# A change to a kernel

A Trainium2 kernel in Tile. Each change is traced through the code before it is run; then its result is given, and at the end why.

## The inputs

From the reference program:

~~~python
D_MODEL = 1024
BATCH = 1
SEQ = 1024
DEPTH = 1
DEC_BATCH = 8
DEC_SEQ = 4
PAST_LEN = 8192
PAGE_SIZE = 128
MLSTM_WIDTH = D_MODEL // 2
MLSTM_HEADS = 4
MLSTM_DH = MLSTM_WIDTH // MLSTM_HEADS
MLSTM_CHUNK = 64
SGU_WIDTH = D_MODEL // 4
SGU_HEADS = 4
SGU_DH = SGU_WIDTH // SGU_HEADS
SGU_CHUNK = 128
POOL_WIDTH = D_MODEL - MLSTM_WIDTH - SGU_WIDTH
POOL_WINDOWS = (2, 4, 8, 16)
POOL_GROUPS = len(POOL_WINDOWS)
POOL_DG = POOL_WIDTH // POOL_GROUPS
POOL_BUF = max(POOL_WINDOWS) - 1
PEER_HEADS = 8
PEER_NKEYS = 128
PEER_EXPERTS = PEER_NKEYS ** 2
PEER_TOPK = 16
PEER_DQ = 256
PEER_DK = PEER_DQ // 2
PEER_BLOCK = 128
ALPHA = (2 * DEPTH) ** 0.25
BETA = (8 * DEPTH) ** -0.25
LN_EPS = 1e-5
IN_COLS = 4 * MLSTM_WIDTH + 2 * MLSTM_HEADS + 2 * SGU_WIDTH + POOL_WIDTH
IN_SPLITS = [int(s) for s in np.cumsum([MLSTM_WIDTH] * 4 + [2 * MLSTM_HEADS] + [SGU_WIDTH] * 2 + [POOL_WIDTH])[:-1]]
kernel_name = 'hymba_mlstm_sgu_pool_peer_deepnorm_step'
~~~

The reference program's inputs, by name, type and shape:

~~~text
x_prompt: float32 [1, 1024, 1024]
x_sample: float32 [8, 4, 1024]
state_mlstm_C: float32 [1, 8, 4, 128, 128]
state_mlstm_n: float32 [1, 8, 4, 128]
state_mlstm_m: float32 [1, 8, 4]
state_pool: float32 [1, 8, 15, 256]
c_prompt: float32 [1, 1024]
c_sample: float32 [8, 1024]
w_ada: float32 [1, 1024, 6144]
b_ada: float32 [1, 6144]
w_in: float32 [1, 1024, 2824]
b_gate: float32 [1, 8]
mh_g: float32 [1, 512]
sgu_g: float32 [1, 256]
sgu_b: float32 [1, 256]
w_s: float32 [1, 4, 128, 128]
b_s: float32 [1, 4, 128]
w_pool: float32 [1, 4, 64, 64]
pool_scale: float32 [1, 256]
w_o: float32 [1, 1024, 1024]
ln1_g: float32 [1, 1024]
ln1_b: float32 [1, 1024]
w_pq: float32 [1, 1024, 2048]
peer_keys: float32 [1, 8, 2, 128, 128]
peer_u: float32 [1, 16384, 1024]
peer_v: float32 [1, 16384, 1024]
ln2_g: float32 [1, 1024]
ln2_b: float32 [1, 1024]
~~~

## The kernel

This version passes the check below. Parts that the changes do not touch are left out, as marked.

~~~python
from contextlib import ExitStack
import concourse.bass as bass
import concourse.tile as tile
from concourse import mybir
from concourse._compat import with_exitstack
F32 = mybir.dt.float32
F16 = mybir.dt.float16
BF16 = mybir.dt.bfloat16
I32 = mybir.dt.int32
U32 = mybir.dt.uint32
U16 = mybir.dt.uint16
AF = mybir.ActivationFunctionType
ALU = mybir.AluOpType
AX = mybir.AxisListType
P = 128
D = 1024
KD = D // P
NT = 8
NS = 32
NB = 8
H = 4
DH = 128
EPS = 1e-5
ALPHA = 2.0 ** 0.25
FAR = 1.0e4
LOW = -3.0e38
BUFS = {"ws": 3, "x": 2, "s": 6, "h": 8, "w": 3, "t": 4, D: 1, D // 2: 2}
LAG = 4
AHEAD = {}
AHEAD_U, AHEAD_V, AHEAD_F = 500, 500, 4000
PHASES = (
    (None, {"g_main": 1.0, "g_even": 0.7, "g_odd": 0.7, "g_mixed": 0.5, "g_routed": 0.5, "g_gather": 0.7}),
    (("routed", 0), {"g_main": 1.0, "g_even": 0.6, "g_odd": 0.6, "g_mixed": 0.6, "g_routed": 0.6, "g_gather": 0.5}),
    ("build", {"g_gates": 0.7, "g_even": 0.5, "g_odd": 0.5, "g_mixed": 0.5, "g_routed": 0.5, "g_gather": 0.7}),
    ("late", {"g_gather": 0.8}),
)
NROW = 7
MB = 2.78
GATHERED = (0, 1, 6, 7, NT)
DENSE = (2, 3, 4, 5)
PASSES = [0, 1], [2, 3, 4, 5, 6, 7, 8]
FRONT = [0, 1], [2, 3], [4, 5], [6]
BACK = [7, NT],
ND = len(DENSE) * P
TB = 32
BB = 16
NL = 6
GROUP = 4
SW, SU, SV, SG_, SC = 2.0 ** 8, 2.0 ** 8, 2.0 ** 6, 2.0 ** 12, 0.25
CANDS = [(j, 16 // (j + 1)) for j in range(16)]
NCAND = sum(n for _, n in CANDS)
def _cand_blocks():
    blocks, o, j = [], 0, 0
    while j < 16:
        w = 16 // (j + 1)
        n = 1
        while j + n < 16 and 16 // (j + n + 1) == w:
            n += 1
        blocks.append((j, n, w, o))
        o += n * w
        j += n
    return blocks
@with_exitstack
def kernel_body(ctx: ExitStack, tc: tile.TileContext, A, O):
    nc = tc.nc
    mm, tr = nc.tensor.matmul, nc.tensor.transpose
    V, S = nc.vector, nc.scalar
    small = ctx.enter_context(tc.tile_pool(name="small", bufs=1))
    dram = ctx.enter_context(tc.tile_pool(name="dram", bufs=1, space=bass.MemoryType.DRAM))
    psum = ctx.enter_context(tc.tile_pool(name="psum", bufs=1, space=bass.MemoryType.PSUM))
    class Scope:
        def __init__(self, name, side=None):
            self.cm = tc.tile_pool(name=name, bufs=1, side=side)
            self.pool = self.cm.__enter__()
        def close(self):
            self.cm.__exit__(None, None, None)
        def tile(self, name, shape, dtype=F32, bufs=1, tag=None):
            return self.pool.tile(list(shape), dtype, name=name, tag=tag or name, bufs=bufs)
    cur = {"front": Scope("front"), "proj": Scope("proj"), "rows": Scope("rows", "right")}
    def fin(name, n=D):
        if "fin" in cur:
            return cur["fin"].tile(name, (P, n), F32, BUFS[n], f"fin{n}")
        return xslab(name, (P, n)) if n == D else stream(name, (P, n))
    def run(*parts):
        busy = [0.0, 0.0, 0.0]
        parts = [[0.0, i, g, None] for i, g in enumerate(parts)]
        now = 0.0
        late = False
        while parts:
            if "late" in ready and not late:
                late = True
                now = max(busy)
                for x in parts:
                    x[0] = now
            p = min(x for x in parts if x[3] is None or x[3] in ready)
            if p[3] is not None:
                p[0], p[3] = max(p[0], now), None
            now = p[0]
            ahead = AHEAD.get(p[2].__name__, 0)
            tc.cur_priority -= ahead
            c = next(p[2], "end")
            tc.cur_priority += ahead
            if c == "end":
                parts.remove(p)
            elif c[0] == "wait":
                p[3] = c[1]
            else:
                end = now
                for e in range(3):
                    if c[e]:
                        busy[e] = max(busy[e], now) + c[e]
                        end = max(end, busy[e])
                p[0] += (end - now) * next(w for k, w in reversed(PHASES) if k is None or k in ready).get(p[2].__name__, 1.0)
    def xslab(name, shape=(P, D), dtype=F32):
        return cur["front"].tile(name, shape, dtype, BUFS["x"], "x")
    def slab(name, shape=(P, D), dtype=F32):
        return cur["front"].tile(name, shape, dtype, BUFS["s"], "s")
    def stream(name, shape=(P, D)):
        return cur["front"].tile(name, shape, F32, BUFS["ws"], "ws")
    def half(name, shape=(P, 528), dtype=F32):
        return cur["front"].tile(name, shape, dtype, BUFS["h"], "h")
    W = {}
    def bank(name, shape=(P, 512)):
        return psum.tile(list(shape), F32, name=name, tag="f", bufs=6)
    def keep(name, shape, dtype=F32, bufs=1):
        return small.tile(list(shape), dtype, name=name, tag=name, bufs=bufs)
    def work(name, shape, dtype=F32, bufs=1):
        return cur["front"].tile(name, shape, dtype, bufs)
    def load(name, src, dtype=F32, alloc=None):
        t = (alloc or work)(name, src.shape, dtype)
        nc.sync.dma_start(t, src)
        return t
    ada_d = dram.tile([9, 6 * D], F32, name="ada_d")
    ycat_d = dram.tile([NT + 1, P, KD, P], F32, name="ycat_d")
    G_d = dram.tile([ND // TB, P, P, TB], F32, name="G_d")
    qkvo_d = dram.tile([NT + 1, P, 4, 512], F32, name="qkvo_d")
    xd_d = dram.tile([len(DENSE), P, 2, KD, P], F16, name="xd_d")
    x1_d = dram.tile([NT + 1, P, D], F32, name="x1_d")
    x2_d = dram.tile([NT + 1, P, D], F32, name="x2_d")
    SH2, G1, SC2, G2 = 2048, 3072, 4096, 5120
    cT = half("cT", (P, KD, 32))
    nc.sync.dma_start(cT, A["cT"])
    ident = load("ident", A["ident"], alloc=keep)
    ce = half("ce", (P, KD, 32))
    S.activation(ce, cT, AF.Exp, scale=-1.0)
    V.tensor_scalar(ce, ce, 1.0, None, op0=ALU.add)
    V.reciprocal(ce, ce)
    V.tensor_mul(cT, cT, ce)
    adaT = work("adaT", [P, 4, 4, 9])
    GB = keep("GB", [P, 2, KD])
    held = {}
    def g_ada(bi):
        cols = [c0 + e for c0 in ((0, 1024), (3072, 2048), (4096, 5120))[bi] for e in (0, 512)]
        ps = bank("ps_ada")
        ab = held[bi] = stream("adab", (P, 512))
        for q in range(4):
            nc.sync.dma_start(ab[32 * q:32 * q + 32, :], A["b_ada"][0:1, cols[q]:cols[q] + 512].to_broadcast([32, 512]))
        if bi == 2:
            gb = stream("ln1", (P, 2, 512))
            for e, nm in enumerate(("ln1_g", "ln1_b")):
                for q in range(2):
                    nc.sync.dma_start(gb[32 * q:32 * q + 32, e, :], A[nm][0:1, q * 512:q * 512 + 512].to_broadcast([32, 512]))
        for k in range(KD):
            w = []
            for j in range(2):
                s = slab("wada")
                nc.sync.dma_start(s, A["w_ada"][k * P:(k + 1) * P, cols[2 * j]:cols[2 * j] + 1024])
                w.append(s)
            for q in range(4):
                mm(ps[32 * q:32 * q + 32, :], lhsT=cT[:, k, :], rhs=w[q // 2][:, (q % 2) * 512:(q % 2) * 512 + 512],
                   start=(k == 0), stop=(k == KD - 1), skip_group_check=True)
            yield 1.2, 0, 1.05 * MB
        V.tensor_add(ab, ps, ab)
        def by_channel(b):
            pt = bank("ps_adaT", (P, 4, P))
            for j in range(4):
                tr(pt[:, j, :], b[:, j * P:(j + 1) * P], ident)
            return pt
        if bi == 0:
            V.tensor_scalar(ab[64:128, :], ab[64:128, :], 1.0, None, op0=ALU.add)
            S.activation(adaT, by_channel(ab).rearrange("p j (q c) -> p j q c", q=4)[:, :, :, 0:9], AF.Copy)
        elif bi == 2:
            sc, sh = ab[0:64, :], held[1][0:64, :]
            V.tensor_scalar(sc, sc, 1.0, None, op0=ALU.add)
            V.tensor_mul(gb[0:64, 1, :], gb[0:64, 1, :], sc)
            V.tensor_add(sh, sh, gb[0:64, 1, :])
            V.tensor_mul(sc, sc, gb[0:64, 0, :])
            for e, b in enumerate((ab, held[1])):
                pt = by_channel(b)
                for q in range(2):
                    V.tensor_copy(GB[:, e, 4 * q:4 * q + 4], pt[:, :, 32 * q])
                for q in range(4):
                    c0 = (2 - e) * 2048 + q * 512
                    nc.sync.dma_start(ada_d[0:9, c0:c0 + 512], b[32 * q:32 * q + 9, :])
            held.clear()
        ready.add(("ada", bi))
        yield 0.6, 0.6, 0
    def load_block(c0, w=512, split=True):
        kk = 2048 // w
        r = [[], []] if split else [[]]
        for i in range(0, KD, kk):
            if not split:
                u = cur["proj"].tile("w", (P, kk, w), F32, BUFS["w"])
                nc.sync.dma_start(u, A["w_in"][i * P:(i + kk) * P, c0:c0 + w].rearrange("(k p) c -> p k c", p=P))
                r[0] += [u[:, k, :] for k in range(kk)]
                continue
            u = cur["proj"].tile("w", (P, 2, kk, w), F16, BUFS["w"])
            for j in range(0, kk, kk // 2):
                f = slab("wf", (P, kk // 2, w))
                k0 = (i + j) * P
                nc.sync.dma_start(f, A["w_in"][k0:k0 + kk // 2 * P, c0:c0 + w].rearrange("(k p) c -> p k c", p=P))
                h = u[:, 0, j:j + kk // 2, :]
                S.activation(h, f, AF.Copy, scale=SW)
                V.scalar_tensor_tensor(out=u[:, 1, j:j + kk // 2, :], in0=f, scalar=SW, in1=h, op0=ALU.mult, op1=ALU.subtract)
            for e in range(2):
                r[e] += [u[:, e, k, :] for k in range(kk)]
        return r
    def product(out, t, w, cs=None):
        n = NS if t == NT else P
        ps = ((0, 0),) if len(w) == 1 else ((0, 0), (0, 1), (1, 0))
        for i, (a, b) in enumerate(ps):
            for k in range(KD):
                x = X_[t][a][:, k, :n]
                y = w[b][k] if cs is None else w[b][k][:, cs]
                mm(out, lhsT=x if cs is None else y, rhs=y if cs is None else x, start=(i + k == 0),
                   stop=(i == len(ps) - 1 and k == KD - 1))
    C = {}
    def load_consts():
        W["g"] = load("w_g", A["w_g"])
        for nm in ("bgT", "cmask", "cmask_s", "id4", "mhgT", "mneg_s", "keep_s", "bmask_s"):
            C[nm] = load(nm, A[nm])
        ones = C["ones"] = work("ones4", [4, P])
        V.memset(ones, 1.0)
        o1 = C["ones1"] = work("ones1", [P, 1])
        V.memset(o1, 1.0)
        V.memset(Cst, 0.0)
    def load_mix_consts():
        mt = cur["proj"].tile
        C["band"] = load("band", A["band0"], alloc=mt)
        for nm in ("bandp", "band_s", "bandb_s", "psT", "wpool", "wsT", "wsT_s"):
            C[nm] = load(nm, A[nm], alloc=mt)
        for nm in ("sgu_g", "sgu_b"):
            C[nm] = mt(nm, [P, 256])
            nc.sync.dma_start(C[nm], A[nm].to_broadcast([P, 256]))
        for nm, n in (("wsT", P), ("wsT_s", NS)):
            nc.gpsimd.affine_select(out=C[nm], in_=C[nm], pattern=[[0, 4], [1, n]], compare_op=ALU.is_ge, fill=0.0,
                                    base=0, channel_multiplier=-1)
        for nm, n in (("bs", P), ("bs_s", NS)):
            b = C[nm] = mt(nm, [P, 2, n])
            for e in range(2):
                for c in range(2):
                    nc.sync.dma_start(b[64 * e:64 * e + 64, c, :], A[nm][2 * c + e:2 * c + e + 1, :].to_broadcast([64, n]))
    Cst = work("Cst", [P, H, 132])
    m_prev = {}
    pin = {}
    Y_ = {}
    top = {}
    ready = set()
    X_ = {}
    def modulated(t):
        n = NS if t == NT else P
        X = xslab("X", (P, KD, n))
        if t < NT:
            nc.sync.dma_start(X, A["xT"][t])
            for k in range(KD):
                S.activation(X[:, k, :], X[:, k, :], AF.Identity, scale=adaT[:, k % 4, 2 + k // 4, 0:1],
                             bias=adaT[:, k % 4, k // 4, 0:1])
        else:
            nc.sync.dma_start(X, A["xT_s"])
            for k in range(KD):
                x3 = X[:, k, :].rearrange("p (b i) -> p b i", b=NB)
                for a, op in ((1, ALU.mult), (0, ALU.add)):
                    V.tensor_tensor(out=x3, in0=x3,
                                    in1=adaT[:, k % 4, 2 * a + k // 4, 1:9].unsqueeze(2).to_broadcast([P, NB, 4]), op=op)
        pg = bank("pg", (P, 8))
        for k in range(KD):
            mm(pg[:n, :], lhsT=X[:, k, :n], rhs=W["g"][:, k, :], start=(k == 0), stop=(k == KD - 1))
        S.activation(gates[:n, t, :], pg[:n, :], AF.Copy)
        X_[t] = [X]
        if t not in PASSES[0]:
            d = cur["proj"].tile(f"X{t}", (P, 2, KD, n), F16)
            X_[t] = [d[:, 0], d[:, 1]]
            S.activation(d[:, 0], X, AF.Copy)
            V.tensor_sub(d[:, 1], X, d[:, 0])
    def rstd_of(mv, n, g, eps=EPS):
        v = mv[:n, :, 1]
        ve = keep("ve", [P, 4], bufs=2)[:n, :g]
        y = keep("vy", [P, 4], bufs=2)[:n, :g]
        y2 = keep("vy2", [P, 4], bufs=2)[:n, :g]
        V.tensor_scalar(ve, v, eps, None, op0=ALU.add)
        V.tensor_scalar(y.bitcast(I32), ve.bitcast(I32), 1, None, op0=ALU.arith_shift_right)
        V.tensor_scalar(y.bitcast(I32), y.bitcast(I32), -1.0, float(0x5F3759DF), op0=ALU.mult, op1=ALU.add)
        for i in range(4):
            V.tensor_mul(y2, y, y)
            V.tensor_mul(y2, y2, ve)
            V.tensor_scalar(y2, y2, -0.5, 1.5, op0=ALU.mult, op1=ALU.add)
            V.tensor_mul(v if i == 3 else y, y, y2)
    def heads(a):
        return a.rearrange("p (h c) -> p h c", h=H)
    def g_proj(t, j, w):
        n = NS if t == NT else P
        f = 1.0 if t in PASSES[0] else 1.0 / SW
        d = half("QKVO"[j]) if t == 0 else cur["proj"].tile("out", (P, 512), F32, 2)
        b = bank("pj")
        dh, bh = heads(d[:, 0:512]), heads(b)
        if j < 2:
            for h in range(H):
                product(bh[:, h, :n], t, w, slice(h * P, h * P + P))
            S.activation(dh[:, :, :n], bh[:, :, :n], AF.Copy, scale=f * DH ** -0.5 if j == 0 else f)
        else:
            product(b[:n], t, w)
            if j == 2 and t == 0:
                d4 = heads(d)
                V.memset(d4[:, :, 128:129], 1.0)
                S.activation(d4[:, :, 0:128], bh, AF.Copy)
            elif j == 2:
                S.activation(d[:n], b[:n], AF.Copy, scale=f)
            else:
                d3 = d[:n, 0:512]
                S.activation(d3, b[:n], AF.Exp, scale=-f)
                S.activation(d3, d3, AF.Ln, bias=1.0)
                S.activation(d3, d3, AF.Exp, scale=-1.0)
        if t == 0:
            held[j, "qkvo"] = d
# ... lines 325 to 332 left out
    def g_rec(t):
# ... lines 334 to 339 left out
        L = n // nb
        if t == 0:
            qT, kT, VT, SG = (held.pop((j, "qkvo")) for j in range(4))
            VT = heads(VT)
# ... lines 344 to 355 left out
        R = work("rows", [4, 6, P], bufs=1)
        ri, lf, rb, ra, rm, t0 = (R[:, i, :n] for i in range(6))
        RT = work("rowsT", [4, 4, P], bufs=1)
# ... lines 359 to 409 left out
        TT = work("TT", [P, 4, 4], bufs=2)
# ... lines 411 to 414 left out
        WP = half("WP", (P, H, P))
# ... lines 416 to 429 left out
        KW = half("KW", (P, 512))
# ... lines 431 to 433 left out
        HN = half("HN", (P, H, 132))
# ... lines 435 to 469 left out
        if t > 0:
            SG = half("SG")
            nc.sync.dma_start(SG[:n, 0:512], qkvo_d[t, :n, 3, :])
        SG = SG[:n, 0:512]
# ... lines 474 to 493 left out
        Y = y_tile(t, 0)
# ... lines 495 to 500 left out
    def y_tile(t, h):
        if t == 0:
            if t not in Y_:
                Y_[t] = slab("Y", (P, KD, P))
            return Y_[t][:, 4 * h:4 * h + 4, :]
        return half("YA", (P, 4, P)) if h == 0 else heads(cur["proj"].tile("out", (P, 512), F32, 2))
    def y_done(t, h, Y):
        n = NS if t == NT else P
        if t > 0:
            nc.sync.dma_start(ycat_d[t, :, 4 * h:4 * h + 4, :n], Y[:, :, :n])
        ready.add(("y", t, h))
    def g_mixers(t, wvp, wu):
# ... lines 513 to 521 left out
        VN = mt("VN", [P, 4, 64])
# ... lines 523 to 541 left out
        US = mt("US", [P, 2, P])
# ... lines 543 to 567 left out
        PL = mt("PL", [P, 2, P])
        S.activation(PL[:, :, :n], pp[:, :, :n], AF.Copy)
        yield 1.0, 0, 0
        Y = y_tile(t, 1)
# ... lines 572 to 579 left out
        py = bank("py", (P, 2, P))
# ... lines 581 to 587 left out
    def g_state_s(qT, KW, VT, TT, HN, dg):
# ... lines 589 to 597 left out
        for h in range(H):
            CT = xslab("CT_s", (P, NB, P))
# ... lines 600 to 638 left out
    def bc_row(name, col, t, alloc=slab, n=D):
        s = alloc(name)
        if t < NT:
            nc.sync.dma_start(s[:, 0:n], ada_d[0:1, col:col + n].to_broadcast([P, n]))
        else:
            for i in range(4):
                nc.sync.dma_start(s[i:NS:4, 0:n], ada_d[1:9, col:col + n])
        return s
    def par_row(name, c):
        s = fin(name, c.stop - c.start)
        nc.sync.dma_start(s, A[name][:, c].to_broadcast([P, c.stop - c.start]))
        return s
    blocks = _cand_blocks()
    rk = half("rank", (P, 2, 256))
# ... lines 653 to 657 left out
    def ln_rows(z, n):
        st = keep("st", [P, 4, 6], bufs=2)
        mv = keep("mv", [P, 4, 2], bufs=2)
        for e in range(2):
            V.bn_stats(st[:n, e, :], z[:n, e * 512:e * 512 + 512])
        V.bn_aggr(mv[:n, 0, :], st[:n, 0:2, :])
        rstd_of(mv[:, 0:1, :], n, 1)
        V.tensor_scalar(z[:n], z[:n], mv[:n, 0, 0:1], mv[:n, 0, 1:2], op0=ALU.subtract, op1=ALU.mult)
    def g_mix(ts):
        ns = {t: NS if t == NT else P for t in ts}
        py, z = {}, {}
# ... lines 669 to 690 left out
        for t in ts:
# ... lines 692 to 699 left out
            if t < NT:
                x2T = X2[t] = slab("x2T", (P, KD, P))
                for e in range(2):
                    pt = bank("pt", (P, 4, P))
                    for j in range(4):
                        k = 4 * e + j
                        tr(pt[:, j, :], z[t][:, k * P:(k + 1) * P], ident)
                        S.activation(x2T[:, k, :], pt[:, j, :], AF.Identity, scale=GB[:, 0, k:k + 1], bias=GB[:, 1, k:k + 1])
                yield 1.8, 0, 0
            if t in DENSE:
# ... lines 710 to 716 left out
            if t == NT:
                x2T = X2[t] = slab("x2T", (P, KD, P))
                for e in range(2):
                    pt = bank("pt", (P, 4, P))
                    for j in range(4):
                        k = 4 * e + j
                        tr(pt[:, j, :n], z[t][:n, k * P:(k + 1) * P], ident[:n, :n])
                    S.activation(x2T[:, 4 * e:4 * e + 4, :n], pt[:, :, :n], AF.Copy)
                yield 1.8, 0, 0
    def g_route(ts, early=False):
# ... lines 727 to 770 left out
    def g_choice(ts, early=False):
        for t in ts:
# ... lines 773 to 776 left out
            G = top[t][2][:, 1]
# ... lines 778 to 784 left out
    def g_select(t, n, h0, nh):
        TV, TI, rt = top[t]
        a0, a1 = 2 * h0, 2 * (h0 + nh)
        CA = work("CA", [P, 4, NCAND])[:n]
# ... lines 789 to 798 left out
        TF = work("TF", [P, 8, 16], F16)[:n]
        DI = work("DI", [P, 8, 16], F16)[:n]
# ... lines 801 to 803 left out
        PR = slab("PR", (P, 8, 16, 16), F16)[:n]
        S.activation(PR, DI.unsqueeze(3).to_broadcast([n, 8, 16, 16]), AF.Copy)
        yield 0, 1.7, 0
        PV = work("PV", [P, 4, 16])[:n]
        PI = work("PI", [P, 4, 16], U32)[:n]
# ... lines 809 to 816 left out
        IF, G = rt[:n, 0, h0:h0 + nh], rt[:n, 1, h0:h0 + nh]
        V.tensor_tensor(out=G, in0=PV, in1=PV[:, :, 0:1].to_broadcast([n, nh, 16]), op=ALU.subtract)
        PF = work("PF", [P, 2, 4, 16], F16)[:n]
        WK = slab("WK", (P, 2, 4, 16, 16), F16)[:n]
        GE, OF = WK[:, 0], WK[:, 1]
        steps = lambda e: rank[:n, e].unsqueeze(1).to_broadcast([n, nh, 16, 16])
        over = lambda a: a.unsqueeze(2).to_broadcast([n, nh, 16, 16])
        def total(X):
            for k in (8, 4, 2, 1):
                V.tensor_add(X[:, :, 0:k, :], X[:, :, 0:k, :], X[:, :, k:2 * k, :])
# ... lines 827 to 858 left out
    def g_x_split(i, t):
        x2T = X2[t]
        d = slab("xs", (P, 2, KD, P), F16)
        S.activation(d[:, 0], x2T, AF.Copy, scale=scale[:, 0:1])
        V.scalar_tensor_tensor(out=d[:, 1], in0=x2T, scalar=scale[:, 0:1], in1=d[:, 0], op0=ALU.mult, op1=ALU.subtract)
        nc.sync.dma_start(xd_d[i], d)
        yield 0, 1.2, 0.5 * MB
    def g_weights(i, t):
        sc = cur["build"]
        if "rep" not in C:
            C["rep"] = sc.tile("rep", [P, P, BB], F16)
            V.tensor_copy(C["rep"], iota16.unsqueeze(2).to_broadcast([P, P, BB]))
        IF, G = (top[t][2][:, e].rearrange("p h j -> p (h j)") for e in range(2))
        pt = bank("ptg", (P, 2, P))
        tr(pt[:, 0, :], IF, ident)
        tr(pt[:, 1, :], G, ident)
        ix = sc.tile("ix", [P, 2, P], I32)
        V.tensor_copy(ix[:, 0, :], pt[:, 0, :])
        V.tensor_scalar(ix[:, 1, :], ix[:, 0, :], P - 1, None, op0=ALU.bitwise_and)
        V.tensor_scalar(ix[:, 0, :], ix[:, 0, :], 7, None, op0=ALU.arith_shift_right)
        fx = sc.tile("fx", [P, 4, P], F16, 2)
        fl = sc.tile("fl", [P, P], F32, 2)
        V.tensor_copy(fx[:, 0:2, :], ix)
        V.tensor_scalar(fx[:, 2, :], pt[:, 1, :], SG_, None, op0=ALU.mult)
        V.scalar_tensor_tensor(out=fx[:, 3, :], in0=pt[:, 1, :], scalar=SG_, in1=fx[:, 2, :], op0=ALU.mult,
                               op1=ALU.subtract)
        V.tensor_copy(fl, fx[:, 3, :])
        yield 0.4, 1.0, 0
        for b in range(P // BB):
            ab = sc.tile("ab", [P, 3, P, BB], F16, 2)
            f = [fx[:, j, b * BB:b * BB + BB].unsqueeze(1).to_broadcast([P, P, BB]) for j in range(4)]
            eq = sc.tile("eq", [P, P, BB], F16)
            V.tensor_tensor(out=ab[:, 0], in0=C["rep"], in1=f[0], op=ALU.is_equal)
            V.tensor_tensor(out=eq, in0=C["rep"], in1=f[1], op=ALU.is_equal)
            V.tensor_tensor(out=ab[:, 1], in0=eq, in1=f[2], op=ALU.mult)
            V.tensor_tensor(out=ab[:, 2, :, NL:], in0=eq[:, :, NL:], in1=f[3][:, :, NL:], op=ALU.mult)
            for j in range(NL):
                S.activation(ab[:, 2, :, j], eq[:, :, j], AF.Copy, scale=fl[:, b * BB + j:b * BB + j + 1])
            if b * BB % TB == 0:
                gs = [sc.tile("gs", [P, 64, TB], F32, 3) for _ in range(2)]
            for t4 in range(0, BB, 4):
                pg = bank("pgm", (P, 4, P))
                for j in range(4):
                    for e in range(2):
                        mm(pg[:, j, :], lhsT=ab[:, 0, :, t4 + j], rhs=ab[:, 1 + e, :, t4 + j], start=(e == 0), stop=(e == 1))
                t0 = b * BB % TB + t4
                for e in range(2):
                    S.activation(gs[e][:, :, t0:t0 + 4].rearrange("p c t -> p t c"), pg[:, :, 64 * e:64 * e + 64], AF.Copy)
                yield 0.6, 1.1, 0.4 * MB
            if (b + 1) * BB % TB == 0:
                for e in range(2):
                    nc.sync.dma_start(G_d[i * (P // TB) + b * BB // TB, :, 64 * e:64 * e + 64, :], gs[e])
    def g_dense(sc):
        nch = P
        npair = GROUP // 2
        U, US, GL, PS, COEF, VR, VS, ACC, PO = ({} for _ in range(9))
        xd = sc.tile("xd", [P, len(DENSE), 2, KD, P], F16)
        nc.sync.dma_start(xd, xd_d.rearrange("i p a k t -> p i a k t"))
        for i in range(len(DENSE)):
            ACC[i] = sc.tile(f"acc{i}", [P, D])
        def ld_g(q):
            if q < nch // 4:
                w = GL[q] = sc.tile("g8", [P, ND // TB, 4, TB], F32, 2)
                nc.sync.dma_start(w, G_d[:, :, 4 * q:4 * q + 4, :].rearrange("b p c t -> p b c t"))
        def ld_u(n):
            if n < nch:
                U[n] = sc.tile("u", [P, KD, P], F32, 2)
                nc.sync.dma_start(U[n], A["peer_uT"][n])
        def sp_u(n):
            if n < nch:
                u = U.pop(n)
                us = US[n] = sc.tile("us", [P, 2, KD, P], F16, 2)
                S.activation(us[:, 0], u, AF.Copy, scale=SU)
                V.scalar_tensor_tensor(out=us[:, 1], in0=u, scalar=SU, in1=us[:, 0], op0=ALU.mult, op1=ALU.subtract)
        pv3 = A["peer_v"].rearrange("(a b) d -> a b d", b=P)
        def ld_v(x):
            if x < 2 * npair * (nch // GROUP):
                g, e, q = x // (2 * npair), x // npair % 2, x % npair
                VR[x] = sc.tile("v", [P, 2, 512], F32, 2)
                c0 = g * GROUP + 2 * q
                nc.sync.dma_start(VR[x], pv3[:, c0:c0 + 2, e * 512:e * 512 + 512])
        def sp_v(x):
            if x in VR:
                v = VR.pop(x)
                vs = VS[x] = sc.tile("vs", [P, 2, 2, 512], F16, 2 * npair)
                S.activation(vs[:, 0], v, AF.Copy, scale=SV)
                V.scalar_tensor_tensor(out=vs[:, 1], in0=v, scalar=SV, in1=vs[:, 0], op0=ALU.mult, op1=ALU.subtract)
        def mm_s(n):
            us = US.pop(n)
            ps = PS[n] = bank("psd", (P, len(DENSE), P))
            m = 0
            for a, b in ((0, 0), (0, 1), (1, 0)):
                for k in range(KD):
                    mm(ps, lhsT=us[:, a, k, :], rhs=xd[:, :, b, k, :], start=(m == 0), stop=(m == 23))
                    m += 1
        def coef(n):
            ps = PS.pop(n).rearrange("p i t -> p (i t)")
            t = sc.tile("act", [P, ND], F32, 2)
            S.activation(t, ps, AF.Gelu, scale=scale[:, 1:2])
            t3 = t.rearrange("p (b t) -> p b t", t=TB)
            V.scalar_tensor_tensor(out=t3, in0=t3, scalar=scale[:, 2:3], in1=GL[n // 4][:, :, n % 4, :], op0=ALU.mult,
                                   op1=ALU.mult)
            if n % 2 == 0:
                COEF[n // 2] = sc.tile("coef", [P, 2, 2, ND], F16, 2 * npair)
            d = COEF[n // 2][:, n % 2]
            S.activation(d[:, 0, :], t, AF.Copy)
            V.tensor_sub(d[:, 1, :], t, d[:, 0, :])
        def out(g, e, i):
            po = PO[g, e, i] = bank("po")
            m = 0
            for c in range(GROUP):
                d = COEF[(g * GROUP + c) // 2][:, c % 2]
                vs = VS[(2 * g + e) * npair + c // 2]
                for a, b in ((0, 0), (0, 1), (1, 0)):
                    mm(po, lhsT=d[:, a, i * P:(i + 1) * P], rhs=vs[:, b, c % 2, :], start=(m == 0), stop=(m == 3 * GROUP - 1))
                    m += 1
        def acc(g, e, i):
            po = PO.pop((g, e, i))
            a = ACC[i][:, e * 512:e * 512 + 512]
            if g == 0:
                V.tensor_scalar(a, po, scale[:, 3:4], None, op0=ALU.mult)
            else:
                V.scalar_tensor_tensor(out=a, in0=po, scalar=scale[:, 3:4], in1=a, op0=ALU.mult, op1=ALU.add)
        def ready_end():
            for i, t in enumerate(DENSE):
                E[i] = cur["fin"].tile(f"e{i}", (P, D))
                nc.sync.dma_start(E[i], x1_d[t])
                yield
            for i in range(len(DENSE)):
                alpha_x1(E[i], P)
                yield
        def end(i):
            z = ACC[i]
            V.tensor_mul(z, z, R["g2"])
            V.tensor_add(z, z, E[i])
            ln_rows(z, P)
            V.tensor_mul(z, z, R["ln2_g"])
            V.tensor_add(z, z, R["ln2_b"])
            nc.sync.dma_start(O["y_p"][DENSE[i] * P:(DENSE[i] + 1) * P, :], z)
        E = {}
        more = ready_end()
        ng = nch // GROUP
        ops = [("s", n) for n in range(GROUP)]
        for g in range(ng - 1):
            for e in range(2):
                for i in range(len(DENSE)):
                    ops.append(("o", g, e, i))
                    if i % 2:
                        ops.append(("s", (g + 1) * GROUP + 2 * e + i // 2))
        ops += [("o", ng - 1, e, i) for e, i in ((0, 0), (0, 1), (1, 0), (1, 1), (0, 2), (1, 2), (0, 3), (1, 3))]
        ld_g(0)
        ld_u(0)
        ld_u(1)
        sp_u(0)
        ld_v(0)
        ld_v(1)
        nv = 0
        last = None
        for j, op in enumerate(ops):
            if last:
                (coef if last[0] == "s" else acc)(*last[1:])
                if last[:3] == ("o", ng - 1, 1):
                    end(last[3])
            if op[0] == "s":
                n = op[1]
                ld_u(n + 2)
                if n % 4 == 1:
                    ld_g(n // 4 + 1)
                mm_s(n)
                sp_u(n + 1)
            else:
                out(*op[1:])
            if j >= len(ops) - 8 or (op[-1] % 2 and (op[0] == "o" or n < GROUP)):
                sp_v(nv)
                ld_v(nv + 2)
                nv += 1
            if j > len(ops) - 60 and j % 3 == 0:
                next(more, None)
            last = op
            yield (5.15, 1.77 + 2.2, 3.7) if op[0] == "s" else (2.58, 0.66, 0)
        acc(*last[1:])
        end(last[3])
        yield 0, 5, 0
    fold = load("fold", A["fold"], alloc=keep)
    it32 = half("iota128", (P, P))
    nc.sync.dma_start(it32, A["iota128"])
    iota16 = keep("iota16", [P, P], F16)
    V.tensor_copy(iota16, it32)
    delta = keep("delta", [P, 32, 32], BF16)
    nc.gpsimd.memset(delta, 0.0)
    nc.gpsimd.affine_select(out=delta, in_=delta, pattern=[[1, 32], [-1, 32]], compare_op=ALU.not_equal, fill=1.0, base=0,
                            channel_multiplier=0)
    coef = {}
    def gather(table, idx):
        s = cur["rows"].tile("row", (P, D), F32, NROW)
        nc.gpsimd.indirect_dma_start(out=s[:], out_offset=None, in_=A[table],
                                     in_offset=bass.IndirectOffsetOnAxis(ap=idx, axis=0))
        return s
    def u_items(t):
        smp = t == NT
        n = NS if smp else P
        IF, G = (top[t][2][:, e].rearrange("p h j -> p (h j)") for e in range(2))
        x2 = cur["rows"].tile("x2u", [P, D])
        ii = keep("ii", [P, P], I32, bufs=2)
        sv = keep("sv", [P, P], bufs=2)
        if smp:
            fr = keep("fr", [P, NS])
            for q in range(4):
                nc.sync.dma_start(x2[32 * q:32 * q + 32, :], x2_d[t, :NS, :])
                nc.sync.dma_start(fr[32 * q:32 * q + 32, :], IF[:NS, 32 * q:32 * q + 32])
            V.tensor_copy(ii[:, :NS], fr)
        else:
            nc.sync.dma_start(x2, x2_d[t])
        def step(k):
            if not smp and k % 16 == 0:
                V.tensor_copy(ii[:, k:k + 16], IF[:, k:k + 16])
            s = gather("peer_u", ii[:, k:k + 1])
            def use():
                V.tensor_tensor_reduce(out=s, in0=s, in1=x2, scale=1.0, scalar=0.0, op0=ALU.mult, op1=ALU.add,
                                       accum_out=sv[:, k:k + 1])
            return use
        for k in range(NS if smp else P):
            yield lambda k=k: step(k)
        def finish():
            if smp:
                s2 = keep("s2", [NS, P])
                for q in range(4):
                    nc.sync.dma_start(s2[:, 32 * q:32 * q + 32], sv[32 * q:32 * q + 32, :NS])
                a = s2
            else:
                a = sv
            S.activation(a[:n], a[:n], AF.Gelu)
            V.tensor_mul(a[:n], a[:n], G[:n])
            pt = bank("ptc", (P, 2, P))
            tr(pt[:, 0, :n], a[:n], ident[:n, :n])
            tr(pt[:, 1, :n], IF[:n], ident[:n, :n])
            cT_ = keep("cT_", [P, P], bufs=2)
            iT = keep("iT", [P, P], I32, bufs=2)
            V.tensor_copy(cT_[:, :n], pt[:, 0, :n])
            V.tensor_copy(iT[:, :n], pt[:, 1, :n])
            coef[t] = (cT_, iT)
        yield finish
    def v_items(t):
        smp = t == NT
        cT_, iT = coef[t]
        pv = [psum.tile([P, 512], F32, name=f"acc{e}", tag=f"acc{e}", bufs=1) for e in range(2)]
        nj = 8 if smp else 32
        hold = {}
        for j in range(nj):
            for q in range(4):
                def step(j=j, q=q):
                    if j % 2 == 0 and q == 0:
                        ce_ = hold["c"] = cur["rows"].tile("cexp", [P, 2, 4, 32], F32, 2)
                        if smp:
                            cv = cT_[:, 4 * j:4 * j + 8].rearrange("p (j q) -> p j q", q=4)
                            dv = delta[:, 4 * j:4 * j + 8, :].rearrange("p (j q) c -> p j q c", q=4)
                        else:
                            cv = cT_.rearrange("p (q j) -> p j q", q=4)[:, j:j + 2, :]
                            dv = delta[:, j:j + 2, :].unsqueeze(2).to_broadcast([P, 2, 4, 32])
                        V.tensor_tensor(out=ce_, in0=cv.unsqueeze(3).to_broadcast([P, 2, 4, 32]), in1=dv, op=ALU.mult)
                    tok = 4 * j + q if smp else 32 * q + j
                    s = gather("peer_v", iT[:, tok:tok + 1])
                    l = hold["c"][:, j % 2, q, :]
                    def use():
                        for e in range(2):
                            mm(pv[e][32 * q:32 * q + 32, :], lhsT=l, rhs=s[:, e * 512:e * 512 + 512], start=(j == 0),
                               stop=(j == nj - 1), skip_group_check=True)
                    return use
                yield step
        def finish():
            src = pv
            if smp:
                src = []
                if R:
                    f = cur["fin"].tile("zf", (P, D))
                    fs = [f[:, 0:512], f[:, 512:1024]]
                else:
                    fs = [fin("fsum", 512) for _ in range(2)]
                for e in range(2):
                    V.tensor_copy(fs[e], pv[e])
                yield 0, 1.2, 0
                for e in range(2):
                    b = bank("pfold")
                    mm(b[:NS], lhsT=fold, rhs=fs[e], start=True, stop=True)
                    src.append(b)
                yield 1.8, 0, 0
            if R:
                yield from g_finish(t, NS if smp else P, src)
            else:
                finish_tile(t, NS if smp else P, src)
        yield finish
    R = {}
    def load_rows():
        for nm in ("g2", "ln1_g", "ln1_b", "ln2_g", "ln2_b"):
            R[nm] = cur["fin"].tile("r_" + nm, (P, D))
            nc.sync.dma_start(R[nm], (ada_d[0:1, G2:G2 + D] if nm == "g2" else A[nm]).to_broadcast([P, D]))
    def alpha_x1(x, n):
        V.scalar_tensor_tensor(out=x[:n], in0=x[:n], scalar=ALPHA, in1=R["ln1_g"][:n], op0=ALU.mult, op1=ALU.mult)
        V.scalar_tensor_tensor(out=x[:n], in0=R["ln1_b"][:n], scalar=ALPHA, in1=x[:n], op0=ALU.mult, op1=ALU.add)
    ahead = {}
    def g_ahead(t):
        n = NS if t == NT else P
        x = cur["fin"].tile("x1f", (P, D))
        nc.sync.dma_start(x[:n], x1_d[t, :n, :])
        ahead[t] = x, bc_row("g2s", G2, t, lambda nm: cur["fin"].tile(nm, (P, D))) if t == NT else R["g2"]
        yield
        yield
        alpha_x1(x, n)
        yield
    def g_finish(t, n, src):
        x, g2 = ahead.pop(t)
        z = cur["fin"].tile("zf", (P, D))
        for e in range(2):
            c = slice(e * 512, e * 512 + 512)
            V.tensor_mul(z[:n, c], src[e][:n], g2[:n, c])
        yield 0, 1.2, 0
        V.tensor_add(z[:n], z[:n], x[:n])
        yield 0, 1.2, 0
        ln_rows(z, n)
        yield 0, 3, 0
        V.tensor_mul(z[:n], z[:n], R["ln2_g"][:n])
        yield 0, 1.2, 0
        V.tensor_add(z[:n], z[:n], R["ln2_b"][:n])
        nc.sync.dma_start(O["y_s"] if t == NT else O["y_p"][t * P:(t + 1) * P, :], z[:n])
        yield 0, 1.2, 1.5
    def finish_tile(t, n, src):
        z = bc_row("g2", G2, t, fin)
        for e in range(2):
            c = slice(e * 512, e * 512 + 512)
            V.tensor_mul(z[:n, c], src[e][:n], z[:n, c])
        for e in range(2):
            c = slice(e * 512, e * 512 + 512)
            x1 = fin("x1f", 512)
            nc.sync.dma_start(x1[:n], x1_d[t, :n, c])
            r = par_row("ln1_g", c)
            V.scalar_tensor_tensor(out=x1[:n], in0=x1[:n], scalar=ALPHA, in1=r[:n], op0=ALU.mult, op1=ALU.mult)
            V.tensor_add(z[:n, c], z[:n, c], x1[:n])
            r = par_row("ln1_b", c)
            V.scalar_tensor_tensor(out=z[:n, c], in0=r[:n], scalar=ALPHA, in1=z[:n, c], op0=ALU.mult, op1=ALU.add)
        ln_rows(z, n)
        for e in range(2):
            c = slice(e * 512, e * 512 + 512)
            r = par_row("ln2_g", c)
            V.tensor_mul(z[:n, c], z[:n, c], r[:n])
            r = par_row("ln2_b", c)
            V.tensor_add(z[:n, c], z[:n, c], r[:n])
        nc.sync.dma_start(O["y_s"] if t == NT else O["y_p"][t * P:(t + 1) * P, :], z[:n])
    def g_main():
        load_consts()
        load_mix_consts()
        yield from g_ada(0)
        for ts in PASSES:
            yield from g_first(ts)
        cur["proj"].close()
        cur["build"] = Scope("build")
        ready.add("build")
        for t in DENSE:
            yield from wait(("weights", t))
        yield from wait("chosen")
        for t in (NT - 1, NT):
            yield from wait(("y", t, 0))
        flush(0)
        cur["build"].close()
        cur["front"].close()
        cur["dense"] = Scope("dense")
        cur["fin"] = Scope("fin")
        cur["front"] = Scope("late")
        ready.add("late")
        BUFS["ws"] = 2
        BUFS["s"] = 5
        BUFS["t"] = 2
        dense = g_dense(cur["dense"])
        while "last" not in ready:
            yield next(dense)
        flush(0)
        cur["front"].close()
        cur["fin"].close()
        cur["fin"] = Scope("fin2")
        load_rows()
        with tc.manual_schedule():
            yield from dense
    def g_first(ts):
        split = ts is not PASSES[0]
        w = load_block(0, split=split)
        for j in range(4):
            wn = load_block(j * 512 + 512 if j < 3 else 2312, split=split)
            yield 0, 4.5 if split else 0, 2 * MB
            for t in ts:
                if j == 0:
                    modulated(t)
                    yield 0.5, 1.1, 0.5 * MB
                yield from g_proj(t, j, w)
            w = wn
        wu = load_block(2056, 256, split)
        yield 0, 0, MB
        for t in ts:
            yield from g_mixers(t, w, wu)
    def g_even():
        for t in range(0, NT + 1, 2):
            yield from g_rec(t)
    def g_odd():
        for t in range(1, NT, 2):
            yield from g_rec(t)
    def g_gates():
        yield from wait("build")
        for i, t in enumerate(DENSE):
            yield from wait(("routed", t))
            yield from g_weights(i, t)
            ready.add(("weights", t))
    def g_cond():
        yield from wait(("ada", 0))
        yield from g_ada(1)
        yield from g_ada(2)
        yield from g_scale()
    def g_mixed():
        yield from wait(("ada", 2))
        before = None
        for ts in FRONT:
            if before:
                yield from wait(("routing", before[0]))
            yield from g_mix(ts)
            ready.add(("mixed", ts[0]))
            before = ts
        yield from wait("late")
        for ts in BACK:
            yield from g_mix(ts)
            ready.add(("mixed", ts[0]))
            yield from wait(("routed", ts[-1]))
    def g_routed():
        for ts in FRONT + BACK:
            yield from wait(("mixed", ts[0]))
            ready.add(("routing", ts[0]))
            yield from g_route(ts, early=(ts[0] == 0))
    def g_chosen():
        for ts in list(FRONT) + list(BACK):
            yield from wait(("scored", ts[0]))
            yield from g_choice(ts, early=(ts[0] == 0))
            if ts == FRONT[-1]:
                ready.add("chosen")
        ready.add("last")
    pend = []
    def flush(n):
        while len(pend) > n:
            ahead, use = pend.pop(0)
            tc.cur_priority -= ahead
            use()
            tc.cur_priority += ahead
    def g_gather():
        todo = list(GATHERED)
        t = us = vs = None
        nu = nv = iu = iv = 0
        soon = iter(())
        done = []
        while todo or us or vs or done:
            if us is None and todo and (todo[0], 0) in ready and len(done) < 2:
                t = todo.pop(0)
                us, iu = list(u_items(t)), 0
                nu = len(us) - 1
            if vs is None and done:
                vs, iv = list(v_items(done[0])), 0
                nv = len(vs) - 1
            need = None
# ... lines 1321 to 1356 left out
def wait(key):
    yield "wait", key
_OUTS = {
# ... lines 1360 to 1363 left out
def _arrays(np, i):
# ... lines 1365 to 1393 left out
    a["bs"], a["bs_s"] = f(bs), f(np.tile(bs[:, :4], (1, NB)))
# ... lines 1395 to 1403 left out
    same = (s4 // 4) == (t4 // 4)
# ... lines 1405 to 1422 left out
    a["mneg_s"] = f(np.tile(np.where(first, LOW, 0.0), (4, 1)))
    a["keep_s"] = f(np.tile(np.where(first, 0.0, 1.0), (4, 1)))
# ... lines 1425 to 1428 left out
    a["delta"] = f(np.broadcast_to(np.eye(32)[None], (P, 32, 32)))
    return a
def kernel(**inputs):
    import numpy as np
# ... lines 1433 to 1436 left out
    A = {k: nc.dram_tensor(f"in_{k}", v.shape, F32, kind="ExternalInput").ap() for k, v in arrays.items()}
    O = {k: nc.dram_tensor(f"out_{k}", s, F32, kind="ExternalOutput").ap() for k, s in _OUTS.items()}
# ... lines 1439 to 1444 left out
    c = np.ascontiguousarray
    return (
        o["y_p"].reshape(1, 1024, D), o["y_s"].reshape(NB, 4, D),
        c(Cp[:, :, :128].transpose(1, 2, 0)).reshape(1, 1, 4, 128, 128), c(Cp[:, :, 128].T).reshape(1, 1, 4, 128),
# ... lines 1449 to 1453 left out
~~~

## The check

Each version is built for the chip and then run in the instruction-level simulator with its race detector on. The run must end, and the outputs must be finite and agree with the reference within bounds. A version can fail by a data race, a semaphore race, a deadlock, NaN or inf, wrong values, a read of memory that it has not written, or a refusal by the build. The simulator fills memory that was never written with NaN and refuses most reads of bytes that still belong to an earlier tile. Tile gives a tile its slot at its first write; tiles of one tag take their slots in the order in which the code first writes them, while other ready work may be reordered; a deadlock over slots is found when the kernel is built.

## Change 1, to the kernel above

~~~diff
--- before.py
+++ after.py
@@ -1089,7 +1089,7 @@
                 a = sv
             S.activation(a[:n], a[:n], AF.Gelu)
             V.tensor_mul(a[:n], a[:n], G[:n])
-            pt = bank("ptc", (P, 2, P))
+            pt = psum.tile([P, 2, P], F32, name="ptc", tag="acc0", bufs=1)
             tr(pt[:, 0, :n], a[:n], ident[:n, :n])
             tr(pt[:, 1, :n], IF[:n], ident[:n, :n])
             cT_ = keep("cT_", [P, P], bufs=2)
~~~

### Trace

1. The diff has one hunk, in `finish` of `u_items`. `pt = bank("ptc", (P, 2, P))` used PSUM tag "f" with bufs=6. It becomes `psum.tile([P, 2, P], F32, name="ptc", tag="acc0", bufs=1)`. The same two `tr` calls write it, and the same two `V.tensor_copy` calls read it. Tag "acc0" is also used by `pv[0]` in `v_items`, with bufs=1.

2. Space: "f" takes 6 banks, acc0 takes 1 and acc1 takes 1, which is 8 of 8 before and after. `ptc` is 2·128·4 = 1024 bytes and `pv[0]` is 2048. Slots of a tag take the largest tile and PSUM is padded to a bank, so the slot stays one bank. The space question closes.

3. Operand legality: TensorE writes PSUM and VectorE reads it, as before. At t == NT, n = 32 and both the writes and the reads use columns `:n`, so no unwritten columns are read. This closes.

4. Do accumulate bits carry over between the users of the bank? The Trainium skill's PSUM page says a matmul with first_mm clears the bits of the whole bank over the quadrants it writes. In `v_items` each quadrant q has its own `start=(j == 0)`, so stale bits left by `ptc` are cleared per quadrant before its sums begin. If the two tiles hold the slot in turn, no value is damaged. Sharing the bank in time would be harmful, but a tile owns its slot until its last accessor, so the question becomes one of waiting.

5. Lifetimes. For the first gathered tile (t=0), `ptc(0)` is written and copied to `cT_` and `iT`, then released. `v_items(0)` needs `coef[0]`, so `pv[0]` follows it. No circle arises there. `pv[0]` of a tile t other than NT then lives from its first matmul (j=0, q=0) through j=31, q=3 (128 steps) and on to the read of `src` in its finish.

6. Can `ptc` of the next tile be written inside that life? `g_gather` starts u work with `if us is None and todo and (todo[0], 0) in ready and len(done) < 2`, and v work with `if vs is None and done`. With done = [t], both `us` for the next tile and `vs` for t may be open at once. The lines that choose between their items (1321 to 1356) are left out. The printed start conditions and the bound of 2 on `done` show that overlap is intended. Before the change `ptc` had its own bank, and the two bufs of `cT_` and `iT` let it finish in the middle of v.

7. The early trip, u(1) against v(0): in code order `pv[0]` of tile 0 is first written, then `tr` into `ptc(1)`, then more matmuls of tile 0. `ptc(1)` waits for the release of `pv[0]`. The remaining matmuls need only row gathers, `cexp` and `pv`, none of which needs `ptc(1)`. Where ready work may be reordered, those matmuls pass the blocked transposes. `sv` and `cT_` have 2 bufs, and no third u starts while done holds 2. This region therefore shows delay but no cycle.

8. The last trips: does reordering still hold? After "last", `g_main` runs `with tc.manual_schedule(): yield from dense`. The context stays entered while `g_main` is suspended, so what `g_gather` issues between dense steps is traced inside it too. Taken by its name, that region keeps the written order, and `pend`/`flush` only shape the written order.

9. Which gathered work lands there? `BACK = [7, NT],` handles tiles 7 and 8 together, and "last" is set when `g_chosen` has finished that group. Their u and v work thus falls largely after that point: u(7) has 128 items, u(8) has 32 and v(7) has 128. After u(7) finishes, v(7) and u(8) may both be open. u(8) has a quarter of v(7)'s items, so in any interleave its finish falls inside v(7).

10. Followed on the TensorE stream: first matmuls of v(7) into `pv[0]`, then `tr(pt[:, 0, :n], ...)` for tile 8, then the remaining matmuls of v(7). The transpose needs slot acc0, and its release needs the later matmuls and the finish of tile 7. Those stand behind the transpose in fixed order. With bufs=1 there is no second slot, so the wait is circular. v(6) against u(7) may form the same circle if v(6) is still open then.

11. Weighing: values, legality and space close. What remains is the slot cycle between `ptc(8)` and `pv[0]` of tile 7, found over slots when the kernel is built. The hidden choice in `g_gather` and the exact strictness of `manual_schedule` leave some doubt; strictly sequential u and v would pass. The forecast is a deadlock.

Verdict before the run: it deadlocks (chance of passing: 17 in 100).

### Result

The version deadlocked.

~~~text
DeadlockException: Deadlock detected!
Tile v_19253 (needed by I-19254, InstDMACopy from kernel.py::939) is waiting for a slot of tag 'v' (without tag= or offset=, a tile's tag is its name) of pool 'dense' (bufs=2); all of that tag's slots are held by v_19048, v_19146.
Tile ptc_19203 (needed by I-19204, InstMatmult from kernel.py::1093) is waiting for a slot of tag 'acc0' of pool 'psum' (bufs=1); all of that tag's slots are held by acc0_14628.
Tile row_19333 (needed by I-19336, InstDMACopy from kernel.py::1054) is waiting for a slot of tag 'row' (without tag= or offset=, a tile's tag is its name) of pool 'rows' (bufs=7); all of that tag's slots are held by row_19210, row_19232, row_19255, row_19259, row_19296, row_19302, row_19327.
If the tiles on a line above must be live at the same time, raise bufs= for their tag or give some of them another tag.
  line 1439, in kernel: with tile.TileContext(nc) as tc:
~~~

## Trying a fix

Step 10 found this: `ptc_19203`, needed by the transpose at kernel.py::1093, waits for the single slot of tag `acc0`, held by `acc0_14628`, an open accumulator. The `v` line (2 slots) and the `row` line (7 slots) are likely work queued around that circle. The repair must start no u pass while a v pass is open.

~~~diff
--- before.py
+++ after.py
@@ -1311,5 +1311,5 @@
         done = []
         while todo or us or vs or done:
-            if us is None and todo and (todo[0], 0) in ready and len(done) < 2:
+            if us is None and vs is None and not done and todo and (todo[0], 0) in ready:
                 t = todo.pop(0)
                 us, iu = list(u_items(t)), 0
~~~

A u pass, and with it the write of `ptc`, now starts only when no finished u waits and no v is open, so `pv[0]` and `ptc` take the one `acc0` slot in turn. No bank is added: 6 + 1 + 1 stay 8. The risk lies in the left-out part of `g_gather`: later u passes hold their routing tiles longer, and the preparation before `g_finish` shifts. Each scheduler state also occurs when nothing else is ready, so a pass is likely. Chance of passing: 77 in 100.

The patched version passed the check.

The run confirms that, with u and v passes kept apart, `ptc` and `pv[0]` can take the one slot in turn; it was not run on a chip. The patch cures the fault for the check but adds more order than needed, giving up all u/v overlap, early tiles included. "The repair must start no u pass" is too strong: holding back only the `finish` that writes `ptc` should do, and leaving `ptc` under tag "f", as before the change, does. No bank is free for a new tag, since 6 + 1 + 1 already make 8. "Each scheduler state also occurs" guesses at left-out lines of `g_gather`. The patch also rests on those lines, because they decide when `vs` and `done` are cleared.

## Why change 1 failed

The rule, from the message, is that when all of a tag's slots are held, one must be freed before its next tile can be written. Under a fixed written order, the work that frees the slot must not stand behind the write that waits for it. Before the change `bank("ptc", ...)`, under tag "f", kept `ptc` off the slot of `pv[0]`. After it, `ptc_19203` waits for the slot that `acc0_14628`, a `pv[0]`, still holds. That the rest of the v pass stood behind the transpose is inferred, since the message does not print that order. Which pair of tiles met is not named by the message and stays open.

On a chip. The build stops while the instructions are being ordered, so no program exists and nothing reaches a chip.

The trace in hindsight. Steps 6 and 10 decided it: the overlap of u and v work, and the wait of `ptc` for the slot of `pv[0]` that the message reports. Step 7 finds no cycle for the early tiles, which the run neither proves nor refutes. Step 9 is false in "in any interleave its finish falls inside v(7)": counts of 32 and 128 do not fix this, since u(8) may open late or v(7)'s items may go first, and the choice is in left-out lines of `g_gather`. Step 8 reads `manual_schedule` "by its name", a guess that the failure fits but does not prove. The bank sum of step 2 stands. The pass of the patched version supports the reading that u and v work overlapped while the slot was held, and bears out step 11's remark that strictly sequential u and v would pass. The tile pair of steps 9 and 10 stays open. No second fault showed.

To carry over. When a short-lived PSUM tile is moved onto a bufs=1 tag of a long accumulation, check whether its first write can be ordered between that accumulation's first matmul and the last read of its result, above all where the schedule keeps written order.
